# A change to a kernel

A Trainium2 kernel in raw Bass for eight cores. Each change is traced through the code before it is run; then its result is given, and at the end why.

## The inputs

From the reference program:

~~~python
D_MODEL = 1024
BATCH = 16
SEQ = 2048
DEPTH = 1
N_META = 16
D_MIX = D_MODEL
C_CONV = D_MIX // 2
CONV_GROUPS = 8
CONV_WIDTH = 31
GLA_V = D_MIX - C_CONV
GLA_HEADS = 4
GLA_DV = GLA_V // GLA_HEADS
GLA_DK = GLA_DV // 2
GLA_K = GLA_HEADS * GLA_DK
GATE_RANK = 16
GATE_TAU = 16.0
CHUNK = 64
META_PAD = CHUNK - N_META
D_FF = int(math.ceil(D_MODEL * 8 / 3 / 256) * 256)
RMS_EPS = 1e-6
LN_EPS = 1e-5
IN_SPLITS = [C_CONV, C_CONV, GLA_K, GLA_K, GLA_V, GLA_V, GATE_RANK]
D_IN = sum(IN_SPLITS)
kernel_name = "hymba_conformer_conv_gla_hybrid"
def setup_inputs(seed: int = 0) -> dict:
    key = jax.random.key(seed)
    ks = jax.random.split(key, 20)
    n = lambda k, shape, s: jax.random.normal(k, shape, jnp.float32) * s
    return {
        "x": n(ks[0], (BATCH, SEQ, D_MODEL), 1.0),
        "meta_tokens": n(ks[1], (N_META, D_MODEL), 1.0),
        "norm_mix_g": 1.0 + n(ks[2], (DEPTH, D_MODEL), 0.02),
        "w_in": n(ks[3], (DEPTH, D_MODEL, D_IN), D_MODEL ** -0.5),
        "conv_w": n(ks[4], (DEPTH, CONV_WIDTH, C_CONV), CONV_WIDTH ** -0.5),
        "conv_b": n(ks[5], (DEPTH, C_CONV), 0.02),
        "conv_ln_g": 1.0 + n(ks[6], (DEPTH, C_CONV), 0.02),
        "conv_ln_b": n(ks[7], (DEPTH, C_CONV), 0.02),
        "gla_w_gate2": n(ks[8], (DEPTH, GATE_RANK, GLA_K), GATE_RANK ** -0.5),
        "gla_gate_b": n(ks[9], (DEPTH, GLA_K), 0.1),
        "gla_norm_g": 1.0 + n(ks[10], (DEPTH, GLA_DV), 0.02),
        "w_out": n(ks[11], (DEPTH, D_MIX, D_MODEL), D_MIX ** -0.5),
        "norm_ffn_g": 1.0 + n(ks[12], (DEPTH, D_MODEL), 0.02),
        "w_ffn_gate": n(ks[13], (DEPTH, D_MODEL, D_FF), D_MODEL ** -0.5),
        "w_ffn_up": n(ks[14], (DEPTH, D_MODEL, D_FF), D_MODEL ** -0.5),
        "w_ffn_down": n(ks[15], (DEPTH, D_FF, D_MODEL), D_FF ** -0.5),
        "norm_final_g": 1.0 + n(ks[16], (D_MODEL,), 0.02),
    }
~~~

## The kernel

This version passes the check below. Parts that the changes do not touch are left out, as marked.

~~~python
import contextlib
import heapq
import numpy as np
import concourse.bass as bass
import concourse.mybir as mybir
from concourse.bass_utils import run_bass_kernel_spmd
F32 = mybir.dt.float32
BF16 = mybir.dt.bfloat16
I32 = mybir.dt.int32
AF = mybir.ActivationFunctionType
ALU = mybir.AluOpType
AX = mybir.AxisListType
D = 1024
KC = 8
# ... lines 15 to 17 left out
NJ = 22
T = 512
HT = T // 2
# ... lines 21 to 49 left out
class Held(list):
# ... lines 51 to 64 left out
class Meter:
# ... lines 66 to 70 left out
    def __getattr__(self, name):
        def f(*args, **kw):
            o = kw["out"] if "out" in kw else args[0]
            n = 1
            for d in o.shape[1:]:
                n *= d
            if name == "dma_start_transpose":
                self.nbytes += 1.6
                self.cost += 0.5
            elif name == "dma_start":
                big = n * o.shape[0] / 360e3
                self.nbytes += big * (1.6 * 3 if o.shape[0] == 16 else 1.6 * 2 if len(o.shape) > 2 else 4 if o.dtype == F32 else 2 if kw["in_"].dtype == BF16 else 4.2)
                self.cost += 0.6 if len(o.shape) > 2 else 0.4
            elif self.eng == "pe":
                fp = name == "matmul" and kw["lhsT"].dtype == F32
                rows = o.shape[0] if name == "matmul" else 128
                part = min(rows, kw["lhsT"].shape[0]) if name == "matmul" else 128
                if part < 128 and not self.tiled:
                    self.tiled = True
                    self.cost += 0.13
                self.cost += (max(n, 64) / 2400.0 + 0.0024) * (4 if fp else 1) * (part / 128.0)
            elif self.eng == "act":
                self.cost += 0.25 + n / 1400.0 + (0.19 if kw.get("accum_out") is not None else 0.0)
                if kw.get("func") == AF.Ln:
                    self.cost += 1.0
            elif self.eng == "dve":
                if name == "tensor_tensor_scan":
                    self.cost += 0.1 + n * 3.1e-3
                else:
                    if name == "tensor_reduce":
                        n = 512
                    self.cost += 0.16 + n / 960.0 * (0.5 if o.dtype == BF16 and name == "tensor_copy" else 1.0)
            else:
                self.cost += 0.15 + n * (2.5e-3 if o.dtype == F32 or name == "tensor_tensor" else 1.3e-3)
            return None
        return f
class Prog:
    ENGS = ("pe", "act", "dve", "pool", "sp")
# ... lines 109 to 113 left out
    def add(self, eng, fn, R=(), W=(), dkey=None, A=()):
        op = Op(eng, fn, dkey is not None, dkey)
        deps = {}
        for b in R:
            if b.lw is not None:
                deps[id(b.lw)] = b.lw
            if b.psum:
                for r in b.rd:
                    if r.eng != eng:
                        deps[id(r)] = r
        for b in W:
            if b.lw is not None:
                deps[id(b.lw)] = b.lw
            for r in b.rd:
                deps[id(r)] = r
        for b in A:
            for r in b.rd + ([b.lw] if b.lw is not None else []):
                deps[id(r)] = r
        deps.pop(id(op), None)
        op.deps = list(deps.values())
        for b in R:
            b.rd.append(op)
        for b in W:
            b.lw = op
            b.rd = []
        if op.dma:
            self.dcount[dkey] = self.dcount.get(dkey, 0) + 16
            op.dval = self.dcount[dkey]
        op.rank = (self.rank, len(self.all))
        m = Meter(eng)
        if fn is not None:
            fn(m)
        op.cost, op.nbytes = m.cost, m.nbytes
        self.all.append(op)
        return op
# ... lines 149 to 247 left out
def build_program(nseq, seqlen):
    assert seqlen % T == 0
    nblk_seq = seqlen // T
    ntok = nseq * seqlen
    nc = bass.Bass("TRN2", target_bir_lowering=False)
    def din(name, shape, dt=F32):
        return nc.dram_tensor(name, list(shape), dt, kind="ExternalInput").ap()
    xin = din("xin", [ntok, D])
    pre_d = din("pre", [16, D])
    wpack = din("wpack", [N_WT, 128, 2048])
    wglp_d = din("wglp", [128, KC, 32])
    g_mix_d = din("norm_mix_g", [1, D])
    g_ffn_d = din("norm_ffn_g", [1, D])
    g_fin_d = din("norm_final_g", [1, D])
    convw4_d = din("conv_w4", [128, 4, 8, 4, 2])
    cvec_d = din("conv_vecs", [128, 3, 8])
    wg2_d = din("wg2p", [128, 256])
    gb_d = din("gate_b", [128, 2])
    gng_d = din("gla_norm_g", [128, 1])
    out = nc.dram_tensor("out", [ntok, D], F32, kind="ExternalOutput").ap()
    wsc = nc.dram_tensor("wsc", [N_WT, 128, 2048], BF16, kind="Internal").ap()
    vsc = nc.dram_tensor("vsc", [2, 4, 2, 16, 8 * (16 + HT)], BF16, kind="Internal").ap()
    es = contextlib.ExitStack()
    with es:
        def sb(name, shape, dt=F32):
            return es.enter_context(nc.sbuf_tensor(name, list(shape), dt))
        h = [[sb(f"h{s_}_{t}", [128, D]) for t in range(NT)] for s_ in range(NH)]
        xn_tm = [sb(f"xn_tm{i}", [128, D], BF16) for i in range(2)]
        xT = sb("xT", [128, NT, KC, 128], BF16)
        x2T = sb("x2T", [128, NT, KC, 128], BF16)
        yT = sb("yT", [128, KC, T], BF16)
# ... lines 279 to 281 left out
        spb = sb("spb", [128, 2, T])
        csb = sb("csb", [128, 2, T])
        mid = sb("mid", [128, 8])
        emid = sb("emid", [128, 8])
        q_in = sb("q_in", [128, 2, T], BF16)
        k_in = sb("k_in", [128, 2, T], BF16)
# ... lines 288 to 294 left out
        actT = sb("actT", [128, NJ, T], BF16)
        ftmp = [sb(f"ftmp{i}", [128, T]) for i in range(2)]
        mtmp = [sb(f"mtmp{i}", [128, T]) for i in range(2)]
# ... lines 298 to 305 left out
        gfin = sb("gfin", [128, D])
        wcv = sb("wcv", [128, 4, 8, 4, 32], BF16)
        ident = sb("ident", [128, 128], BF16)
        id16 = sb("id16", [128, 16])
        ones = sb("ones", [128, 128])
        par = sb("par", [128, 128])
        par_bf = sb("par_bf", [128, 128], BF16)
        mask = sb("mask", [128, 128])
        wgl = sb("wgl", [128, KC, 32], BF16)
        wg2 = sb("wg2", [128, 256])
        small = sb("small", [128, 27])
        cvec, gb, gng = small[:, 0:24].rearrange("p (k n) -> p k n", k=3), small[:, 24:26], small[:, 26:27]
        def carve(j0, nch, dt):
            v = actT[:, j0:j0 + nch, :].rearrange("p a n -> p (a n)")
            return v.bitcast(F32) if dt == F32 else v
        m_xT = carve(0, 2, BF16).rearrange("p (k n) -> p k n", k=KC)
        m_lrT = carve(2, 1, F32)[:, 0:128]
        m_spb = carve(3, 1, F32).rearrange("p (a n) -> p a n", a=2)
        m_csb = carve(4, 1, F32).rearrange("p (a n) -> p a n", a=2)
        m_kin = carve(5, 1, BF16)[:, 0:256].rearrange("p (a n) -> p a n", a=2)
        m_ktm = carve(6, 1, BF16)[:, 0:256].rearrange("p (a n) -> p a n", a=2)
        m_vtm = carve(7, 1, BF16).rearrange("p (a n) -> p a n", a=2)
        convw4 = carve(8, 1, F32).rearrange("p (c g w a) -> p c g w a", c=4, g=8, w=4)
        identf = carve(9, 1, F32)[:, 0:128]
# ... lines 330 to 334 left out
        def build(wseq):
# ... lines 336 to 347 left out
            BvT = [Buf(f"vT{c}") for c in range(4)]
# ... lines 349 to 354 left out
            Bsp = [Buf(f"sp{hp}") for hp in range(2)]
# ... lines 356 to 366 left out
            Bact = [Buf(f"act{j}") for j in range(NJ)]
# ... lines 368 to 372 left out
            Bc = Buf("const")
# ... lines 374 to 393 left out
            def wissue(r, n, after=(), hold=None):
# ... lines 395 to 397 left out
                if tile in stored:
                    op = P.add("sp", lambda e: e.dma_start(out=dst, in_=wsc[tile]), R=[Bwsc[tile]], W=[B_], dkey=f"wh{sl}")
                    op.rank = (P.rank - 30.0, op.rank[1])
                else:
# ... lines 402 to 406 left out
                    def write(after=()):
                        P.add("sp", lambda e: e.dma_start(out=wsc[tile], in_=dst), R=[B_], A=after, W=[Bwsc[tile]], dkey=f"ws{sl}")
# ... lines 409 to 434 left out
            def cload(dst, src, eng="sp", key=None):
                ncst[0] += 1
                P.add(eng, lambda e: e.dma_start(out=dst, in_=src), W=[Bc2(dst)], dkey=key or ("const" + eng))
# ... lines 438 to 443 left out
            def gain(gt, gd, nm, after=()):
                b = Bgain[id(gt)] = Buf(nm)
                P.add("sp", lambda e: e.dma_start(out=gt[:], in_=gd.partition_broadcast(128)), A=after, W=[b], dkey=nm)
            P.add("dve", lambda e: e.memset(h[2][3][:], 0.0), W=[Bh[2][3]])
            Bpre = Buf("pre")
            P.add("sp", lambda e: e.dma_start(out=h[2][3][56:64, :], in_=pre_d[0:8, :]), A=[Bh[2][3]], W=[Bpre], dkey="pre")
            P.add("sp", lambda e: e.dma_start(out=h[2][3][120:128, :], in_=pre_d[8:16, :]), W=[Bh[2][3]], dkey="h2_3")
            for t in range(NT):
                P.add("sp", lambda e, t=t: e.dma_start(out=h[0][t][:], in_=xin[t * 128:(t + 1) * 128, :]),
                      W=[Bh[0][t]], dkey=f"h0_{t}")
            gain(gmix, g_mix_d, "gm")
            if wseq is not None:
                hold = []
                for r, n in [(1, 0), (1, 1), (1, 2), (1, 3)]:
                    wissue(r, n, after=[Bh[0][1]], hold=held_in)
            cload(wgl[:], wglp_d, eng="pool")
            if wseq is not None:
                for r, n in [(0, 0), (0, 1), (0, 2), (0, 3), (2, 0), (2, 1)]:
                    wissue(r, n, after=[Bh[0][1]], hold=hold)
                for write in hold:
                    write([Bw[NW + 1]])
            cload(wg2[:], wg2_d)
            cload(gb[:], gb_d)
            cload(convw4[:], convw4_d)
            cload(cvec[:], cvec_d)
            cload(gng[:], gng_d)
            Bid = Bc2(0)
            P.add("pool", lambda e: e.memset(identf[:], 0.0), W=[Bid])
            P.add("pool", lambda e: e.affine_select(out=identf[:], in_=identf[:], pattern=[[-1, 128]],
                                                    compare_op=ALU.not_equal, fill=1.0, base=0,
                                                    channel_multiplier=1), R=[Bid], W=[Bid])
            Bmk = Bc2(0)
            P.add("pool", lambda e: e.memset(mask[:], 1.0), W=[Bmk])
            for a in range(2):
# ... lines 478 to 482 left out
            P.add("dve", lambda e: e.tensor_copy(out=ident[:], in_=identf[:]), R=[Bid], W=[Bident])
# ... lines 484 to 486 left out
            def build_par():
                for dst, src, ax in ((id16[:], identf[:].rearrange("p (k a b) -> p a k b", a=16, b=4), AX.XY),
                                     (par2, identf[:].rearrange("p (k a) -> p a k", a=2), AX.X)):
                    P.add("dve", lambda e, dst=dst, src=src, ax=ax: e.tensor_reduce(
                        out=dst, in_=src, axis=ax, op=ALU.add), R=[Bid, Bact[9]], W=[Bpar])
                for dst in (par, par_bf):
                    P.add("dve", lambda e, dst=dst: e.tensor_copy(
                        out=dst[:].rearrange("p (k a) -> p k a", a=2), in_=par2.unsqueeze(1).to_broadcast([128, 64, 2])),
                        R=[Bpar, Bact[9]], W=[Bpar])
            Bpar = Buf("par")
            def build_consts():
                allc = list(cbufs)
                P.add("dve", lambda e: e.tensor_scalar(out=gb[:], in0=gb[:], scalar1=-1.0, scalar2=None, op0=ALU.mult),
                      R=allc + [BvT[2]], W=[Bc])
                P.add("dve", lambda e: e.tensor_scalar(out=cvec[:, 1:3, :], in0=cvec[:, 1:3, :], scalar1=0.5, scalar2=None,
                                                       op0=ALU.mult), R=[Bc], W=[Bc])
                P.add("dve", lambda e: e.tensor_scalar(out=gng[:], in0=gng[:], scalar1=0.5, scalar2=None, op0=ALU.mult),
                      R=[Bc], W=[Bc])
                P.add("dve", lambda e: e.tensor_scalar(out=convw4[:], in0=convw4[:], scalar1=0.5, scalar2=None, op0=ALU.mult),
                      R=[Bc], W=[Bc])
            Bwcv = [Buf(f"wcv{c}") for c in range(4)]
            def build_wcv():
                for c in range(4):
                    for a in range(2):
                        P.add("dve", lambda e, c=c, a=a: e.tensor_tensor(
                            out=wcv[:, c].rearrange("p g w (n a) -> p (g w) n a", a=2)[:, :, :, a],
                            in0=convw4[:, c].rearrange("p g w a -> p (g w) a")[:, :, a:a + 1].to_broadcast([128, 32, 16]),
                            in1=id16[:].unsqueeze(1).to_broadcast([128, 32, 16]), op=ALU.mult),
                            R=[Bc, Bpar, Bact[8]], W=[Bwcv[c]])
            def newton_col(stt, Bst_, scale, eps):
                a, y, b, t_ = stt[:, 1:2], stt[:, 2:3], stt[:, 3:4], stt[:, 4:5]
                P.add("dve", lambda e: e.tensor_scalar(out=a, in0=stt[:, 0:1], scalar1=scale, scalar2=eps,
                                                       op0=ALU.mult, op1=ALU.add), R=[Bst_], W=[Bst_])
                P.add("dve", lambda e: e.tensor_scalar(out=y.bitcast(I32), in0=a.bitcast(I32), scalar1=-0.5,
                                                       scalar2=RSQRT_MAGIC, op0=ALU.mult, op1=ALU.add), R=[Bst_], W=[Bst_])
                P.add("dve", lambda e: e.tensor_scalar(out=b, in0=a, scalar1=-0.5, scalar2=None, op0=ALU.mult),
                      R=[Bst_], W=[Bst_])
                for _ in range(2):
                    P.add("dve", lambda e: e.scalar_tensor_tensor(out=t_, in0=y, scalar=b, in1=y, op0=ALU.mult,
                                                                  op1=ALU.mult), R=[Bst_], W=[Bst_])
                    P.add("dve", lambda e: e.scalar_tensor_tensor(out=y, in0=t_, scalar=1.5, in1=y, op0=ALU.add,
                                                                  op1=ALU.mult), R=[Bst_], W=[Bst_])
                return y
            def newton_row(v, B_, scale, eps):
                a, y, b, t_ = v[1], v[2], v[3], v[4]
                P.add("dve", lambda e: e.tensor_scalar(out=a, in0=v[0], scalar1=scale, scalar2=eps,
                                                       op0=ALU.mult, op1=ALU.add), R=B_, W=B_)
                P.add("dve", lambda e: e.tensor_scalar(out=y.bitcast(I32), in0=a.bitcast(I32), scalar1=-0.5,
                                                       scalar2=RSQRT_MAGIC, op0=ALU.mult, op1=ALU.add), R=B_, W=B_)
                P.add("dve", lambda e: e.tensor_scalar(out=b, in0=a, scalar1=-0.5, scalar2=None, op0=ALU.mult),
                      R=B_, W=B_)
                for _ in range(2):
                    P.add("dve", lambda e: e.tensor_tensor(out=t_, in0=y, in1=y, op=ALU.mult), R=B_, W=B_)
                    P.add("dve", lambda e: e.tensor_tensor(out=t_, in0=t_, in1=b, op=ALU.mult), R=B_, W=B_)
                    P.add("dve", lambda e: e.scalar_tensor_tensor(out=y, in0=t_, scalar=1.5, in1=y, op0=ALU.add,
                                                                  op1=ALU.mult), R=B_, W=B_)
                return y
            def norm(ht, Bht, gt, slot, also=()):
# ... lines 545 to 549 left out
                P.add("dve", lambda e: e.scalar_tensor_tensor(out=xn_tm[i][:], in0=ht[:], scalar=y, in1=gt[:],
                                                              op0=ALU.mult, op1=ALU.mult),
                      R=[Bht, Bs_, Bgain[id(gt)]], W=[Bxn[i]])
                return i
            def scrap(early=False):
                if early:
                    return actT[:, 18:20, :].rearrange("p a n -> p (a n)"), Bact[18:20]
                return yT[:, 4:6, :].rearrange("p a n -> p (a n)"), ByTg
            def norm_stat(ht, Bht, w, slot, early=False):
                junk, Bjunk = scrap(early)
                P.add("act", lambda e: e.activation(out=junk, in_=ht[:], func=AF.Square, accum_out=stb[w][:, 0, slot:slot + 1]),
                      R=[Bht], W=list(Bjunk) + [Bstb[w][slot]])
            def norm_all(w):
                return newton_row([stb[w][:, k, :] for k in range(6)], Bstb[w], 1.0 / D, RMS_EPS)
            def norm_apply(ht, Bht, gt, y, w, slot):
                i = nxt("xn", 2)
                P.add("dve", lambda e: e.scalar_tensor_tensor(out=xn_tm[i][:], in0=ht[:], scalar=y[:, slot:slot + 1], in1=gt[:],
                                                              op0=ALU.mult, op1=ALU.mult),
                      R=[Bht, Bgain[id(gt)]] + Bstb[w], W=[Bxn[i]])
                return i
            def transp(i, dst, Bdst, dma=True):
                if not dma:
                    pt, Bpt = mps()
                    ptb = pt[:].bitcast(BF16).rearrange("p (k n) -> p k n", k=KC)
                    def tr(e):
                        ins = None
                        for kc in range(KC):
                            ins = e.transpose(out=ptb[:, kc, :], in_=xn_tm[i][:, kc * 128:(kc + 1) * 128], identity=ident[:])
                        return ins
                    P.add("pe", tr, R=[Bxn[i], Bident], W=[Bpt])
                    if isinstance(dst, list):
                        for k in range(2):
                            P.add("act", lambda e, k=k: e.activation(out=dst[k], in_=ptb[:, :, k * 64:(k + 1) * 64], func=AF.Copy),
                                  R=[Bpt], W=[Bdst[k]])
                    else:
                        P.add("act", lambda e: e.activation(out=dst, in_=ptb, func=AF.Copy), R=[Bpt], W=[Bdst])
                    return
                if isinstance(dst, list):
# ... lines 588 to 592 left out
            def mm8(pt_ap, lhs, rhs):
                def f(e):
                    ins = None
                    for kc in range(KC):
                        ins = e.matmul(pt_ap, lhsT=lhs(kc), rhs=rhs(kc), start=(kc == 0), stop=(kc == KC - 1))
                    return ins
                return f
            def mixer(bi, row0, first, meta):
# ... lines 601 to 603 left out
                else:
                    Bvtm, Bsc = BvT, Bsp
# ... lines 606 to 610 left out
                def halves(a):
                    return a.rearrange("p (t a m) -> p t a m", a=2, m=64)
                def timed(a):
                    return a.rearrange("p (t m a) -> p t a m", a=2, m=64)
# ... lines 615 to 638 left out
                if meta:
                    @unit(0.6, "mt")
                    def _():
                        transp(norm(h[2][3], Bh[2][3], gmix, 0, [Bpre]), m_xT, Bact[0], False)
                        Bact[1].lw = Bact[0].lw
                for t in range(NT):
                    @unit(0.6, f"xt{t}")
                    def _(t=t):
                        xni[t] = norm_apply(h[hs][t], Bh[hs][t], gmix, stt["n1"], 0, t)
                        a, u = t // 2, t % 2
                        transp(xni[t], [xT[:, 2 * u + k, :, a * 64:(a + 1) * 64] for k in range(2)], [BxT[2 * u + k][a] for k in range(2)],
                               bi > 3)
                pbank = early_ps if bi == 1 else mps
                tbuf = ftm if bi == 1 else mtm
# ... lines 653 to 672 stand in the diff
                for c in range(4):
                    @unit(3.5, f"c{c}")
                    def _(c=c):
                        if c % 2 == 0:
                            wt_g[c // 2] = conv_w[c] if bi == 1 else wget(W_GATE + c // 2, W_VAL + c // 2, r=int(bi < 2))
                            conv_w[c] = wt_g[c // 2]
                        (wg, Bwg), (wv, Bwv) = wt_g[c // 2]
                        wg3 = wg[:].rearrange("p (k n) -> p k n", k=KC)
                        wv3 = wv[:].rearrange("p (k n) -> p k n", k=KC)
                        cs = slice((c % 2) * 128, (c % 2) * 128 + 128)
                        for nm, src, Bsrc, n in streams:
                            pg, Bpg = pbank()
                            P.add("pe", mm8(pg[:, 0:n], lambda kc: wg3[:, kc, cs], lambda kc, src=src: src(kc)),
                                  R=[Bwg] + list(Bsrc), W=[Bpg])
                            th, Bth = tbuf()
                            P.add("act", lambda e, pg=pg, th=th, n=n: e.activation(out=th[:, 0:n], in_=pg[:, 0:n], func=AF.Tanh,
                                                                                  scale=0.5), R=[Bpg], W=[Bth])
                            pv, Bpv = pbank()
                            P.add("pe", mm8(pv[:, 0:n], lambda kc: wv3[:, kc, cs], lambda kc, src=src: src(kc)),
                                  R=[Bwv] + list(Bsrc), W=[Bpv])
                            if nm == "m":
                                P.add("dve", lambda e, pv=pv, th=th: e.scalar_tensor_tensor(
                                    out=vT[:, c, :, 0:16], in0=th[:, 0:128].rearrange("p (a m) -> p a m", a=2)[:, :, 48:64], scalar=1.0,
                                    in1=pv[:, 0:128].rearrange("p (a m) -> p a m", a=2)[:, :, 48:64], op0=ALU.add,
                                    op1=ALU.mult), R=[Bpv, Bth], W=[Bhist[c]])
                            else:
                                for a in range(2):
                                    P.add("dve", lambda e, pv=pv, th=th, a=a: e.scalar_tensor_tensor(
                                        out=vT[:, c, a, 16:16 + HT].rearrange("p (t m) -> p t m", t=NT),
                                        in0=halves(th[:])[:, :, a, :], scalar=1.0, in1=halves(pv[:])[:, :, a, :], op0=ALU.add,
                                        op1=ALU.mult), R=[Bpv, Bth], W=[BvT[c]])
                        if c % 2 == 1 and bi:
                            wdone(wt_g[c // 2])
                for i in range(2):
                    @unit(0.1, f"rep{i}")
                    def _(i=i):
                        c = 2 * i + 1
                        assert all(applied[k] == bi for k in (c - 1, c))
                        eng = "pool" if bi > 1 else "sp"
                        src, Bv, n = vsc[bi % 2], Bvsc[bi % 2], 8 * (16 + HT) - 4
                        for k in (c - 1, c):
                            P.add(eng, lambda e, k=k: e.dma_start(out=src[k].rearrange("a q (g n) -> (q g) a n", g=8), in_=vT[:, k]),
                                  R=[BvT[k], Bhist[k]], W=[Bv[k]], dkey=f"{eng}vs{bi % 2}_{k}")
                        for k in (c - 1, c):
                            rows = src[k].rearrange("a q n -> (a q) n")[:, 1:1 + n]
                            rows = bass.AP(tensor=rows.tensor, offset=rows.offset, ap=[[8 * (16 + HT), 32], [1, 4], [1, n]])
                            P.add(eng, lambda e, k=k, rows=rows: e.dma_start(
                                out=rep[:, k].rearrange("p g n -> p (g n)")[:, 0:n], in_=rows),
                                R=[Bv[k]], A=[Bycv[k], Bysq[k]], W=Brep[k], dkey=f"{eng}rep{k}")
                        if c == 3:
                            P.add("pool", lambda e: e.tensor_copy(out=hist0[:], in_=vT[:, :, :, 0:16]), R=Bhist, W=[Bhist0]) if meta else None
                            P.add("pool", lambda e: e.tensor_copy(out=vT[:, :, :, 0:16], in_=vT[:, :, :, HT:HT + 16]), R=BvT, W=Bhist)
# ... lines 725 to 732 left out
                def _():
                    if meta:
                        gate_z(lambda kc: m_xT[:, kc, :], [Bact[0]], 128, m_lrT, Bact[2], m_spb, [Bact[3], Bact[3]])
                    gate_z(lambda kc: xT[:, :, kc, :], BxTa, T, lrT, Bcs[0], spb, Bsp)
                for t in range(NT):
                    @unit(1.8, f"v{t}")
                    def _(t=t):
                        if t == 0:
                            wt_g["v"] = wget(W_V, W_V + 1)
                        v_tile(lambda kc: xT[:, t, kc, :], BxT[t], v_tm(t), Bvtm[t])
# ... lines 743 to 746 left out
                def _():
                    v_tile(lambda kc: m_xT[:, kc, :], [Bact[0]], m_vtm, Bact[7])
                    wdone(wt_g["v"])
                def v_tile(src, Bsrc, dst, Bdst):
# ... lines 751 to 753 left out
                    P.add("pe", mm8(pv[:], lambda kc: src(kc), lambda kc: ws[kc // 4][:, kc % 4, :]),
                          R=[B0, B1] + list(Bsrc), W=[Bpv])
                    P.add("act", lambda e: e.activation(out=dst, in_=pv[:].rearrange("p (a n) -> p a n", a=2), func=AF.Copy), R=[Bpv], W=[Bdst])
                for i in range(2):
                    @unit(2.0, f"conv{i}")
                    def _(i=i):
# ... lines 760 to 773 left out
                        for c in cp:
                            for dst, Bd, fn in ((ycv[c], Bycv[c], AF.Identity), (ysq[c], Bysq[c], AF.Square)):
                                for r in range(2):
                                    P.add("act", lambda e, c=c, r=r, dst=dst, fn=fn: e.activation(
                                        out=dst[:, r * HT:(r + 1) * HT], in_=pcv[c][0][:, r * HT:(r + 1) * HT], func=fn,
                                        bias=cvec[:, 0, 2 * c + r:2 * c + r + 1]), R=[pcv[c][1], Bc] + Brep[c], W=[Bd])
                def decay(sp, Bsp_, cs, Bcs_, nt):
                    cs4 = cs.rearrange("p a (t n) -> p (a t) n", n=128)
                    mm_, em_ = mid[:, 0:2 * nt], emid[:, 0:2 * nt]
                    sp4 = sp.rearrange("p a (t n) -> p (a t) n", n=128)
                    for i in range(2 * nt):
                        P.add("dve", lambda e, i=i: e.tensor_tensor_scan(
                            out=cs4[:, i, :], data0=ones[:], data1=sp4[:, i, :], initial=0.0,
                            op0=ALU.mult, op1=ALU.add), R=list(Bsp_) + [Bc], W=list(Bcs_))
                    P.add("dve", lambda e: e.tensor_copy(out=mm_.unsqueeze(2), in_=cs4[:, :, 63:64]), R=list(Bcs_), W=[Bmid])
                    P.add("dve", lambda e: e.tensor_tensor(out=cs4, in0=cs4, in1=mm_.unsqueeze(2).to_broadcast([128, 2 * nt, 128]),
                                                           op=ALU.subtract), R=list(Bcs_) + [Bmid], W=list(Bcs_))
                    P.add("act", lambda e: e.activation(out=sp, in_=cs, func=AF.Exp, scale=1.0 / 16), R=list(Bcs_) + list(Bsp_), W=list(Bsp_))
                    P.add("act", lambda e: e.activation(out=cs, in_=cs, func=AF.Exp, scale=-1.0 / 16), R=list(Bcs_), W=list(Bcs_))
                    P.add("act", lambda e: e.activation(out=em_, in_=mm_, func=AF.Exp, scale=-1.0 / 16), R=[Bmid], W=[Bemid])
                @unit(1.0, "decay")
                def _():
                    P.add("act", lambda e: e.activation(out=m_spb, in_=m_spb, func=AF.Ln, bias=1.0), R=[Bact[3]], W=[Bact[3]])
                    P.add("act", lambda e: e.activation(out=spb[:], in_=spb[:], func=AF.Ln, bias=1.0), R=Bsp, W=Bsp)
                    decay(m_spb, [Bact[3]], m_csb, [Bact[4]], 1)
                    decay(spb[:], Bsp, csb[:], Bcs, NT)
                @unit(4.4, "ln")
                def _():
# ... lines 802 to 818 left out
                    P.add("pool", lambda e: e.tensor_tensor(out=ms, in0=ms, in1=mu[:, HT:T], op=ALU.add), R=[Bmu], W=[Bmu])
                    P.add("pe", lambda e: e.matmul(p1[:, 0:HT], lhsT=par[:], rhs=ms, start=True, stop=True), R=[Bmu, Bpar], W=[Bp1])
                    P.add("pe", mm2, R=Bysq + [Bpar], W=[Bp2])
                    P.add("act", lambda e: e.activation(out=ms, in_=p1[:, 0:HT], func=AF.Copy, scale=1.0 / CC), R=[Bp1], W=[Bmu])
                    P.add("act", lambda e: e.activation(out=ss, in_=p1[:, 0:HT], func=AF.Square, scale=1.0 / CC), R=[Bp1], W=[Brs_])
                    P.add("dve", lambda e: e.scalar_tensor_tensor(out=ss, in0=p2[:, 0:HT], scalar=1.0 / CC, in1=ss,
                                                                  op0=ALU.mult, op1=ALU.subtract), R=[Bp2, Brs_], W=[Brs_])
                    if bi:
                        P.add("act", lambda e: e.activation(out=spb[:], in_=spb[:], func=AF.Ln, bias=1.0), R=Bsp, W=Bsp)
                    P.add("act", lambda e: e.activation(out=ss, in_=ss, func=AF.Ln, bias=LN_EPS), R=[Brs_], W=[Brs_])
                    P.add("act", lambda e: e.activation(out=ss, in_=ss, func=AF.Exp, scale=-0.5), R=[Brs_], W=[Brs_])
# ... lines 830 to 832 left out
                if meta:
                    @unit(3.0, "km")
                    def _():
                        wt_g["k"] = wget(W_K, r=2)
                        (wk, Bwk), = wt_g["k"]
                        wk3 = wk[:].rearrange("p (k n) -> p k n", k=KC)
                        for hp in range(2):
                            pk, Bpk = mps()
                            P.add("pe", mm8(pk[:, 0:128], lambda kc, hp=hp: wk3[:, kc, hp * 128:(hp + 1) * 128],
                                            lambda kc: m_xT[:, kc, :]), R=[Bwk, Bact[0]], W=[Bpk])
                            P.add("dve", lambda e, pk=pk, hp=hp: e.tensor_tensor(out=halves(m_kin[:, hp, :]), in0=halves(pk[:, 0:128]),
                                                                                in1=timed(m_spb[:, hp, :]), op=ALU.mult),
                                  R=[Bpk, Bact[3]], W=[Bact[5]])
# ... lines 846 to 852 left out
                        P.add("pe", ktr, R=[Bact[5], Bident], W=[Bpt])
                        P.add("dve", lambda e: e.tensor_copy(out=m_ktm, in_=ptb[:, 0:256].rearrange("p (a n) -> p a n", a=2)),
                              R=[Bpt], W=[Bact[6]])
# ... lines 856 to 865 left out
                        P.add("pe", mmkv, R=[Bact[6], Bact[7]], W=[Bpkv])
                        for hp in range(2):
                            P.add("dve", lambda e, hp=hp: e.tensor_scalar(
                                out=S[:, s0, hp, :], in0=pkv[:, hp * 128:(hp + 1) * 128], scalar1=m_csb[:, hp, 127:128], scalar2=None,
                                op0=ALU.mult), R=[Bpkv, Bact[4]], W=[BS[s0]])
                        P.add("pool", lambda e: e.tensor_copy(out=S0[:], in_=S[:, s0]), R=[BS[s0]], W=[BS0])
                @unit(3.5, "k")
                def _():
# ... lines 874 to 876 left out
                    wk3 = wk[:].rearrange("p (k n) -> p k n", k=KC)
                    for hp in range(2):
                        pk, Bpk = mps()
                        P.add("pe", mm8(pk[:], lambda kc, hp=hp: wk3[:, kc, hp * 128:(hp + 1) * 128], lambda kc: xT[:, :, kc, :]),
                              R=[Bwk] + BxTa, W=[Bpk])
                        P.add("dve", lambda e, pk=pk, hp=hp: e.tensor_tensor(out=halves(k_in[:, hp, :]), in0=halves(pk[:]),
                                                                            in1=timed(spb[:, hp, :]), op=ALU.mult), R=[Bpk] + Bsp, W=[Bk[hp]])
                    wdone(wt_g["k"])
                @unit(3.5, "q")
                def _():
                    wt_g["q"] = wget(W_Q, r=0 if bi else 2)
                    (wq, Bwq), = wt_g["q"]
                    wq3 = wq[:].rearrange("p (k n) -> p k n", k=KC)
                    for hp in range(2):
                        pq, Bpq = mps()
                        P.add("pe", mm8(pq[:], lambda kc, hp=hp: wq3[:, kc, hp * 128:(hp + 1) * 128], lambda kc: xT[:, :, kc, :]),
                              R=[Bwq] + BxTa, W=[Bpq])
                        for a in range(2):
                            P.add("dve", lambda e, pq=pq, hp=hp, a=a: e.scalar_tensor_tensor(
                                out=halves(q_in[:, hp, :])[:, :, a, :], in0=halves(pq[:])[:, :, a, :], scalar=0.125,
                                in1=timed(csb[:, hp, :])[:, :, a, :], op0=ALU.mult, op1=ALU.mult), R=[Bpq, Bcs[hp]], W=[Bq[hp]])
                    wdone(wt_g["q"])
                def ln_apply(c):
# ... lines 900 to 904 left out
                    for src, Bs_, op in ((mu, Bmu, ALU.subtract), (rs, Brs_, ALU.mult)):
                        P.add("dve" if bi == 0 and c % 2 else "pool", lambda e, src=src, op=op: e.tensor_tensor(
                            out=y2, in0=y2, in1=src[:, 0:HT].unsqueeze(1).to_broadcast([128, 2, HT]), op=op),
                            R=[Bycv[c], Bs_], W=[Bycv[c]])
                    for dst, Bd, fn in ((yth[c], Bysq[c], AF.Tanh), (y, Bycv[c], AF.Identity)):
                        for r in range(2):
                            k = 2 * c + r
                            P.add("act", lambda e, r=r, k=k, dst=dst, fn=fn: e.activation(
                                out=dst[:, r * HT:(r + 1) * HT], in_=y[:, r * HT:(r + 1) * HT], func=fn,
                                scale=cvec[:, 1, k:k + 1], bias=cvec[:, 2, k:k + 1]), R=[Bycv[c], Bc], W=[Bd])
                    P.add("dve", lambda e: e.scalar_tensor_tensor(out=ysq[c], in0=yth[c], scalar=1.0, in1=y, op0=ALU.add,
                                                                  op1=ALU.mult), R=[Bycv[c]], W=[Bysq[c]])
                    if c % 2 == 1:
                        cs = slice(c - 1, c + 1)
# ... lines 919 to 965 left out
                def _():
# ... lines 967 to 992 left out
                    for t in range(NT):
                        for hh in range(2):
                            rows = slice(hh * 64, (hh + 1) * 64)
# ... lines 996 to 1028 left out
                def o_tile(t):
# ... lines 1030 to 1046 left out
                    P.add("dve", lambda e: e.tensor_reduce(out=v[0], in_=sq[:].rearrange("p (a n) -> p a n", a=4), axis=AX.X,
# ... lines 1048 to 1050 left out
                    for hd in range(4):
                        hsl = slice(hd * 128, (hd + 1) * 128)
                        P.add("dve", lambda e, hd=hd, hsl=hsl: e.scalar_tensor_tensor(
                            out=y_tm[i][:, hsl], in0=po[:, hsl], scalar=y[:, hd:hd + 1], in1=s_[:, hsl], op0=ALU.mult,
                            op1=ALU.mult), R=[Bpo, Bsto[i]] + Bs_, W=[Bytm[i]])
                def y_tile(t):
# ... lines 1057 to 1066 left out
                    P.add("act", lambda e: e.activation(out=yg, in_=ptb.rearrange("p h (a m) -> p h a m", a=2), func=AF.Copy,
                                                        scale=gng[:, 0:1]), R=[Bpt, Bc], W=[ByTg[t]])
# ... lines 1069 to 1075 left out
                for cb in range(2):
                    for t in range(NT):
                        @unit(1.8, f"out{cb}{t}")
                        def _(cb=cb, t=t):
# ... lines 1080 to 1084 left out
                            P.add("pe", mm8(pt[:], lambda kc: yT[:, kc, t * 128:(t + 1) * 128], lambda kc: ws[kc // 4][:, kc % 4, :]),
# ... lines 1086 to 1112 left out
            def ffn(hs, orow0, firstb, last):
                units = []
                wt = {}
                for j in range(NJ):
                    def gu(j=j):
# ... lines 1118 to 1120 left out
                        wg3 = wg[:].rearrange("p (k n) -> p k n", k=KC)
                        wu3 = wu[:].rearrange("p (k n) -> p k n", k=KC)
                        cs = slice((j % 2) * 128, (j % 2) * 128 + 128)
                        b = 2 * (j % 2)
                        pg, Bpg, pu, Bpu = ps[b], Bps[b], ps[b + 1], Bps[b + 1]
                        if firstb and j < 2:
                            for t in range(NT):
                                for p_, Bp_, w3, Bw_ in ((pg, Bpg, wg3, Bwg), (pu, Bpu, wu3, Bwu)):
                                    P.add("pe", mm8(p_[:, t * 128:(t + 1) * 128], lambda kc, w3=w3: w3[:, kc, cs],
                                                    lambda kc, t=t: x2T[:, t, kc, :]), R=[Bw_, Bx2T[t]], W=[Bp_])
                        else:
                            P.add("pe", mm8(pg[:], lambda kc: wg3[:, kc, cs], lambda kc: x2T[:, :, kc, :]), R=[Bwg] + Bx2T, W=[Bpg])
                            P.add("pe", mm8(pu[:], lambda kc: wu3[:, kc, cs], lambda kc: x2T[:, :, kc, :]), R=[Bwu] + Bx2T, W=[Bpu])
                        th, Bth = ftm()
                        P.add("act", lambda e: e.activation(out=th[:], in_=pg[:], func=AF.Tanh, scale=0.5), R=[Bpg], W=[Bth])
                        P.add("dve", lambda e: e.scalar_tensor_tensor(out=th[:], in0=th[:], scalar=1.0, in1=pg[:], op0=ALU.add,
                                                                      op1=ALU.mult), R=[Bpg, Bth], W=[Bth])
                        P.add("dve", lambda e: e.scalar_tensor_tensor(out=actT[:, j, :], in0=th[:], scalar=0.5, in1=pu[:],
                                                                      op0=ALU.mult, op1=ALU.mult), R=[Bpu, Bth], W=[Bact[j]])
# ... lines 1140 to 1155 left out
                for cb in range(2):
                    if last and cb == 1:
                        continue
                    for s_ in range(6):
                        def down(cb=cb, s_=s_):
                            wt[1] = wget(W_FD + 6 * cb + s_)
                            (wd, Bwd), = wt[1]
                            for t in range(NT):
                                P.add("pe", lambda e, t=t: down_mm(e, wd, t, js_of(s_), 4 * s_),
                                      R=[Bwd] + [Bact[j] for j in js_of(s_)], W=[Bps[t]])
# ... lines 1166 to 1169 left out
                def stat(t):
                    junk, Bjunk = scrap()
                    P.add("act", lambda e: e.activation(out=junk, in_=h[hs][t][:], func=AF.Square, accum_out=stf[:, 0, t:t + 1]),
                          R=[Bh[hs][t]], W=list(Bjunk) + [Bstf[t]])
                def rsq(t0, t1):
                    return newton_row([stf[:, k, t0:t1] for k in range(6)], Bstf[t0:t1], 1.0 / D, RMS_EPS)
                def finish(t0, t1, y):
                    for t in range(t0, t1):
                        ht, Bht = h[hs][t], Bh[hs][t]
                        P.add("dve", lambda e, t=t, ht=ht: e.scalar_tensor_tensor(
                            out=ht[:], in0=ht[:], scalar=y[:, t - t0:t - t0 + 1], in1=gfin[:], op0=ALU.mult, op1=ALU.mult),
                            R=[Bht, Bstf[t], Bgain[id(gfin)]], W=[Bht])
                        P.add("pool" if not last else "sp", lambda e, t=t, ht=ht: e.dma_start(out=out[orow0 + t * 128:orow0 + (t + 1) * 128, :], in_=ht[:]),
# ... lines 1183 to 1189 left out
                def down_last():
                    wds = [wget(W_FD + 6 + s_, r=0 if s_ < NWM else 1)[0] for s_ in range(6)]
                    for t in range(NT):
                        for s_ in range(6):
                            wd, Bwd = wds[s_]
                            P.add("pe", lambda e, t=t, s_=s_, wd=wd: down_mm(e, wd, t, js_of(s_), 4 * s_),
                                  R=[Bwd] + [Bact[j] for j in js_of(s_)], W=[Bps[t]])
# ... lines 1197 to 1203 left out
            blocks = [(s_i * seqlen + b * T, b == 0) for s_i in range(nseq) for b in range(nblk_seq)]
# ... lines 1205 to 1241 left out
        _, wseq = build(None)
        P, _ = build(wseq)
# ... lines 1244 to 1247 left out
        with nc.Block() as blk:
# ... lines 1249 to 1261 left out
            def _(e):
                P.emit("sp", e, esem, dsem)
    return nc
def make_in_maps(inputs, nseq, seqlen, n_cores):
    f = lambda k: np.asarray(inputs[k], np.float32)
    x = np.ascontiguousarray(inputs["x"], dtype=np.float32)
    pre = np.ascontiguousarray(f("meta_tokens").reshape(8, 2, D).transpose(1, 0, 2).reshape(16, D))
    def cols(w, c0, n, k0=0, nk=KC):
        return w[k0 * 128:(k0 + nk) * 128, c0:c0 + n].reshape(nk, 128, n).transpose(1, 0, 2).reshape(128, nk * n)
    def regroup(v):
        return v.reshape(4, 16, 2, 4, -1).transpose(0, 2, 3, 1, 4).reshape(v.shape)
    w_in, w_out = f("w_in")[0], f("w_out")[0]
    w_out = np.concatenate([regroup(w_out[:CC]), w_out[CC:]], axis=0)
    w_fg, w_fu, w_fd = f("w_ffn_gate")[0], f("w_ffn_up")[0], f("w_ffn_down")[0]
    tiles = [cols(w_in, 512, 256), cols(w_in, 768, 256), cols(w_in, 0, 256), cols(w_in, 256, 256),
             cols(w_in, 1024, 256), cols(w_in, 1280, 256),
             cols(w_in, 1536, 512, 0, 4), cols(w_in, 1536, 512, 4, 4),
             cols(w_in, 2048, 512, 0, 4), cols(w_in, 2048, 512, 4, 4)]
    tiles += [cols(w_out, 512 * cb, 512, 4 * k, 4) for cb in range(2) for k in range(2)]
    tiles += [cols(w_fg, 256 * j, 256) for j in range(11)]
    tiles += [cols(w_fu, 256 * j, 256) for j in range(11)]
    wfdp = np.concatenate([w_fd, np.zeros((256, D), np.float32)], axis=0)
    tiles += [cols(wfdp, 512 * cb, 512, 4 * s_, 4) for cb in range(2) for s_ in range(6)]
    wpack = np.ascontiguousarray(np.stack(tiles, 0))
    wglp = np.zeros((128, KC, 32), np.float32)
    wglp[:, :, 0:16] = w_in[:, 2560:2576].reshape(KC, 128, 16).transpose(1, 0, 2)
    wg2 = np.zeros((4, 32, 256), np.float32)
    wg2[:, 0:16, :] = f("gla_w_gate2")[0]
    cw = np.zeros((33, 4, 16, 8), np.float32)
    cw[1:32] = f("conv_w")[0][::-1].reshape(31, 4, 16, 8)
    conv_w4 = np.zeros((2, 16, 4, 4, 8, 4, 2), np.float32)
    for i in range(4):
        for ph in range(2):
            for w in range(4):
                for a in range(2):
                    conv_w4[ph, :, 3 - i, :, :, w, a] = cw[8 * w + 2 * i + 1 - ph + a].transpose(1, 0, 2)
    conv_w4 = conv_w4.reshape(128, 4, 8, 4, 2)
    vecs = np.stack([np.repeat(regroup(f(k)[0]).reshape(8, 64).T, 2, axis=0) for k in ("conv_b", "conv_ln_g", "conv_ln_b")], axis=1)
    common = {
        "pre": pre,
        "wpack": wpack,
        "wglp": wglp,
        "norm_mix_g": f("norm_mix_g").reshape(1, D),
        "norm_ffn_g": f("norm_ffn_g").reshape(1, D),
        "norm_final_g": f("norm_final_g").reshape(1, D),
        "conv_w4": conv_w4,
        "conv_vecs": np.ascontiguousarray(vecs),
        "wg2p": np.ascontiguousarray(wg2.reshape(128, 256)),
        "gate_b": np.ascontiguousarray(f("gla_gate_b")[0].reshape(2, 128).T),
        "gla_norm_g": f("gla_norm_g").reshape(128, 1),
    }
    maps = []
    for c in range(n_cores):
        m = dict(common)
        m["xin"] = np.ascontiguousarray(x[c * nseq:(c + 1) * nseq].reshape(-1, HT, 2, D).transpose(0, 2, 1, 3)).reshape(
            nseq * seqlen, D)
        maps.append(m)
    return maps
def kernel(**inputs):
    x = inputs["x"]
    bsz, seqlen, _ = x.shape
# ... lines 1323 to 1325 left out
    res = run_bass_kernel_spmd(nc, in_maps, core_ids=list(range(N_CORES)))
    outs = [np.asarray(r["out"], dtype=np.float32).reshape(-1, 2, HT, D).transpose(0, 2, 1, 3).reshape(nseq, seqlen, D)
            for r in res.results]
    return np.concatenate(outs, axis=0)
~~~

## The check

Each version is built for the chip and then run in the instruction-level simulator with its race detector on. The run must end, and the outputs must be finite and agree with the reference within bounds. A version can fail by a data race, a semaphore race, a deadlock, NaN or inf, wrong values, a read of memory that it has not written, or a refusal by the build. The simulator fills memory that was never written with NaN and refuses most reads of bytes that still belong to an earlier tile. The race detector takes semaphore waits and drains, with what follows from them, as order. Queue order serves between TensorE's matmuls and transposes, except in the row-tile case below; on another engine it does not order a compute instruction's write after an earlier compute instruction's read, whatever the distance. It also counts as data races, when nothing orders them, two engines on one PSUM bank and 32-partition quadrant, reads included; two matmuls from different row tiles of one tiling mode into one bank and quadrant; and two Pool instructions in which different Q7 cores both read or both write the same 16 partitions, the cores being counted from each operand's start partition. A wait on an engine's compute instruction covers its earlier compute instructions. Most reads of SBUF or PSUM bytes last written under another tensor's name are refused, padding included.

## Change 1, to the kernel above

~~~diff
--- before.py
+++ after.py
@@ -653,20 +653,31 @@
                 streams = ([("m", lambda kc: m_xT[:, kc, :], [Bact[0]], 128)] if meta else []) + [("x", lambda kc: xT[:, :, kc, :], BxTa, T)]
                 def gate_z(src, Bsrc, n, lr, Blr_, sp, Bsp_):
                     pl, Bpl = pbank()
+                    w = n // 4
                     def mml(e):
                         ins = None
                         for kc in range(KC):
-                            g = kc % 4
-                            ins = e.matmul(pl[g * 32:(g + 1) * 32, 0:n], lhsT=wgl[:, kc, :], rhs=src(kc),
-                                           start=(kc < 4), stop=(kc >= 4))
+                            for g in range(4):
+                                ins = e.matmul(pl[g * 32:(g + 1) * 32, 0:w], lhsT=wgl[:, kc, :], rhs=part(src(kc), g),
+                                               start=(kc == 0), stop=(kc == KC - 1))
                         return ins
+                    def part(a, g):
+                        return a[:, g, :] if n == T else a[:, g * w:(g + 1) * w]
                     P.add("pe", mml, R=list(Bsrc) + [Bc], W=[Bpl])
-                    P.add("act", lambda e: e.activation(out=lr[:, 0:n], in_=pl[:, 0:n], func=AF.Copy), R=[Bpl], W=[Blr_])
+                    P.add("act", lambda e: e.activation(out=lr[:, 0:w], in_=pl[:, 0:w], func=AF.Copy), R=[Bpl], W=[Blr_])
+                    pzs = [pbank(), pbank()]
+                    def mmz(e):
+                        ins = None
+                        for k in range(2):
+                            for g in range(4):
+                                hp = (g + k) % 2
+                                ins = e.matmul(pzs[hp][0][:, g * w:(g + 1) * w],
+                                               lhsT=wg2[g * 32:(g + 1) * 32, hp * 128:(hp + 1) * 128],
+                                               rhs=lr[g * 32:(g + 1) * 32, 0:w], start=True, stop=True)
+                        return ins
+                    P.add("pe", mmz, R=[Blr_, Bc], W=[pzs[0][1], pzs[1][1]])
                     for hp in range(2):
-                        pz, Bpz = pbank()
-                        P.add("pe", lambda e, pz=pz, hp=hp: e.matmul(
-                            pz[:, 0:n], lhsT=wg2[:, hp * 128:(hp + 1) * 128], rhs=lr[:, 0:n], start=True, stop=True),
-                            R=[Blr_, Bc], W=[Bpz])
+                        pz, Bpz = pzs[hp]
                         P.add("act", lambda e, pz=pz, hp=hp: e.activation(
                             out=timed(sp[:, hp, 0:n]), in_=halves(pz[:, 0:n]), func=AF.Exp, scale=-1.0, bias=gb[:, hp:hp + 1]),
                             R=[Bpz, Bc], W=[Bsp_[hp]])
~~~

### Trace

1. The diff is one hunk inside `gate_z`, in five parts.
- `w = n // 4`: 128 for the main stream (n = T = 512), 32 for the meta stream (n = 128).
- `mml`: from 8 matmuls, K-chunks spread over four partition groups, to 32 matmuls into `pl[g*32:(g+1)*32, 0:w]`, token quarter g on group g, `start=(kc == 0)`. New helper `part`.
- The ScalarE copy narrows from `0:n` to `0:w` on `pl` and `lr`.
- `pzs = [pbank(), pbank()]` and `mmz`: 8 matmuls with K = 32, operands `wg2[g*32:(g+1)*32, ...]` and `lr[g*32:(g+1)*32, 0:w]`, issued as one op with `W=[pzs[0][1], pzs[1][1]]`.
- The two K = 128 matmuls into `pz` are removed; the Exp activations read `pzs[hp]`.

2. Shapes in `mml`. `wgl` is [128, 8, 32] bf16, so `lhsT=wgl[:, kc, :]` gives K = 128, M = 32. Main stream: `src(kc)` is `xT[:, :, kc, :]`, shape [128, NT, 128]. NT is not printed; the old rhs had to fill 512 columns, so NT = 4, and `a[:, g, :]` is [128, 128], equal to w. Meta stream: `m_xT[:, kc, :]` is [128, 128] and `a[:, g*32:(g+1)*32]` is [128, 32], equal to w = 32. `part` is defined after `mml` but before `P.add("pe", mml, ...)` calls it through the Meter. Output starts are partitions 0, 32, 64, 96, which the Trainium skill, TensorE: Matmul & The Clock Gate, lists as the legal tile positions. Shapes agree.

3. Accumulation in `mml`. Do four open groups in one bank clear each other's written-bits? kc = 0: g = 0..3 each carry `start=True` and write partitions 0-31, 32-63, 64-95, 96-127. kc = 3: all four add. kc = 7: all four add with `stop=True`. The Trainium skill, PSUM — Partial Sum Buffer, states that the first-matmul flag clears the bank only on the quadrants the matmul writes, so each group has its own quadrant and one start. All 32 matmuls use rows 0-127 of the array, so they differ in column tile only, and queue order holds between them. Group g ends with the full 1024-term projection of token quarter g: 16 real rows and 16 zero rows from the zero columns of `wglp`.

4. The copy. `in_=pl[:, 0:w]` covers 128 partitions by w columns, all written in step 3. `R=[Bpl]` waits for the op whose returned instruction is the last matmul. `W=[Blr_]` is unchanged. `mmz` reads `lr[g*32:(g+1)*32, 0:w]`, the exact bytes written by the copy under the same name, after `R=[Blr_, Bc]`. Columns w..n-1 of `lr` are no longer read by the printed lines. No unwritten read arises here.

5. Values in `mmz`. `wg2[:, 0:16, :] = f("gla_w_gate2")[0]` repeats the gate matrix in each 32-row group with rows 16-31 zero. The old matmul summed four partial projections over K = 128; the new one takes group g alone, which now holds the whole projection for its tokens. Output columns `g*w:(g+1)*w` are the positions that token quarter g held in the old `0:n` order: tile t = g for the main stream, columns 32g..32g+31 for meta. Coverage: k = 0 writes (g, hp) = (0,0), (1,1), (2,0), (3,1); k = 1 writes (0,1), (1,0), (2,1), (3,0). All eight pairs appear once. Several `start=True` matmuls in one bank clear bits and leave data, and nothing accumulates. The arithmetic equals the old one.

6. Operands of `mmz`. lhsT and rhs both start at partition 32g, both fp32 (`wg2` is declared F32, `m_lrT` is carved as F32; the declaration of `lrT` is left out). M = 128, output start partition 0, at most 128 fp32 columns. The row position 0/32/64/96 matches the operand start, as the TensorE page requires. A start at 96 on the input side is new in this function; the page lists it as legal.

7. Bank allocation. `pbank()` is called twice before any use, and both buffers stand in `W`, so `mmz` waits for the earlier writers and readers of both banks. The rotation of `mps` and `early_ps` is left out; the number and order of calls per `gate_z` stay at three. Even if `pl`'s bank returned as one of `pzs`, its reader, the copy, precedes `mmz` through `Blr_`.

8. Row tiles and banks in `mmz`. With K = 32 and operands at partition 32g, matmul g runs on row tile g. With M = 128 every matmul writes all four quadrants of its bank. In issue order, with A = `pzs[0]` and B = `pzs[1]`, meta call first (w = 32):
- i0: k=0, g=0, row tile 0, bank A, columns 0:32
- i1: g=1, row tile 1, bank B, columns 32:64
- i2: g=2, row tile 2, bank A, columns 64:96
- i3: g=3, row tile 3, bank B, columns 96:128
- i4: k=1, g=0, row tile 0, bank B, columns 0:32
- i5: g=1, row tile 1, bank A, columns 32:64
- i6: g=2, row tile 2, bank B, columns 64:96
- i7: g=3, row tile 3, bank A, columns 96:128

Is anything placed between i0 and i2? They are row tiles 0 and 2 of the same 32-row, 128-column mode, both into bank A on the same quadrants. The eight matmuls are issued inside one function given to a single `P.add("pe", mmz, ...)`; `deps` is computed once for the op, and the function holds no wait and no drain, and returns only the last instruction. Queue order is all that lies between them. The alternation `hp = (g + k) % 2` separates neighbours i0/i1, i1/i2 and i2/i3 only; i3 and i4 are adjacent and both write bank B from row tiles 3 and 0. The Trainium skill, PSUM — Partial Sum Buffer, states that different row tiles cannot access one bank at the same time, that software has to synchronise them, and that disjoint columns of the same bank and quadrant still collide. The TensorE page adds that matmuls on distinct row groups start a few nanoseconds apart and overlap, so i0 to i3 are in flight together. The check counts exactly this pair as a data race and excludes queue order across row tiles. Each bank receives four unordered writers from four row tiles.

9. Remaining places. The Exp activations have `R=[Bpz, Bc]`; the last writer of both buffers is `mmz`, whose signal sits on i7, and matmuls complete in program order by the TensorE page. ScalarE therefore reads either bank only after TensorE has finished with both. The removed matmuls carried `R=[Blr_, Bc], W=[Bpz]`, and `mmz` carries the same set. Semaphore counts come from code that is left out; one PE op replaces two. No SBUF is added.

10. Weighing. Shapes, accumulation, values and cross-engine order close in steps 2 to 7 and 9. The one open risk ahead of the run is a build refusal of an fp32 K = 32 operand at partition 96, which no printed line or skill statement points to. The fault of step 8 does not depend on the schedule: it lies inside one op and is met in the first `gate_z` call, at i2 against i0 in bank A. The forecast is a data race, a PSUM bank conflict between row tiles.

Verdict before the run: it fails with a data race (chance of passing: 7 in 100).

### Result

The version failed with a data race.

~~~text
PsumBankConflict: PSUM bank conflict (core 0): PE WRITE(ps6) and the earlier PE WRITE(ps6) both use PSUM bank 6, partitions 0-31, and nothing orders them: the earlier instruction is PE instruction #201 and engine PE is only synchronized with PE instructions through #200. PSUM collision: two Tensor Engine matmuls from different row tiles (stationary operands at SBUF partitions 0 and 64, tiling mode 32x128) write the same PSUM bank quadrant (partitions 0-127 and 0-127) without ordering. The PE array runs different row tiles of one tiling mode concurrently; on trn2 this is NRT error 1004 (PSUM_COLLISION) at 4 or more fp32 columns per matmul and silently wrong sums at 1-2 columns.
Prior Instruction I-271 :  PE Matmult out=[dt.float32@ps6_set:[[512, 128], [1, 32]]] in=[dt.float32@actT_set+512:[[5632, 32], [1, 32]], dt.float32@wg2_set:[[256, 32], [1, 128]]] start_tensor_calc=True stop_tensor_calc=True tile_size=(32, 128) tile_position=(0, 0) 
Current Instruction I-273 :  PE Matmult out=[dt.float32@ps6_set+64:[[512, 128], [1, 32]]] in=[dt.float32@actT_set+360960:[[5632, 32], [1, 32]], dt.float32@wg2_set+16384:[[256, 32], [1, 128]]] start_tensor_calc=True stop_tensor_calc=True tile_size=(32, 128) tile_position=(64, 0) 
~~~

## Trying a fix

Step 8 found this fault: instructions I-271 and I-273 are its i0 and i2, row tiles 0 and 64 writing ps6 in the first `mmz`, with only queue order between them. The repair must give each bank one row tile, or put a read between two tiles' uses of it.

~~~diff
--- before.py
+++ after.py
@@ -666,20 +666,24 @@
                     P.add("pe", mml, R=list(Bsrc) + [Bc], W=[Bpl])
                     P.add("act", lambda e: e.activation(out=lr[:, 0:w], in_=pl[:, 0:w], func=AF.Copy), R=[Bpl], W=[Blr_])
-                    pzs = [pbank(), pbank()]
-                    def mmz(e):
-                        ins = None
-                        for k in range(2):
-                            for g in range(4):
-                                hp = (g + k) % 2
-                                ins = e.matmul(pzs[hp][0][:, g * w:(g + 1) * w],
+                    def zout(hp, g):
+                        v = timed(sp[:, hp, 0:n])
+                        return v[:, g, :, :] if n == T else v[:, 0, g // 2, (g % 2) * w:(g % 2 + 1) * w]
+                    def zin(pz, hp):
+                        v = pz[:, hp * w:(hp + 1) * w]
+                        return halves(v)[:, 0, :, :] if n == T else v
+                    for g in range(4):
+                        pz, Bpz = pbank()
+                        def mmz(e, g=g, pz=pz):
+                            ins = None
+                            for hp in range(2):
+                                ins = e.matmul(pz[:, hp * w:(hp + 1) * w],
                                                lhsT=wg2[g * 32:(g + 1) * 32, hp * 128:(hp + 1) * 128],
                                                rhs=lr[g * 32:(g + 1) * 32, 0:w], start=True, stop=True)
-                        return ins
-                    P.add("pe", mmz, R=[Blr_, Bc], W=[pzs[0][1], pzs[1][1]])
-                    for hp in range(2):
-                        pz, Bpz = pzs[hp]
-                        P.add("act", lambda e, pz=pz, hp=hp: e.activation(
-                            out=timed(sp[:, hp, 0:n]), in_=halves(pz[:, 0:n]), func=AF.Exp, scale=-1.0, bias=gb[:, hp:hp + 1]),
-                            R=[Bpz, Bc], W=[Bsp_[hp]])
+                            return ins
+                        P.add("pe", mmz, R=[Blr_, Bc], W=[Bpz])
+                        for hp in range(2):
+                            P.add("act", lambda e, pz=pz, hp=hp, g=g: e.activation(
+                                out=zout(hp, g), in_=zin(pz, hp), func=AF.Exp, scale=-1.0, bias=gb[:, hp:hp + 1]),
+                                R=[Bpz, Bc], W=[Bsp_[hp]])
                 for c in range(4):
                     @unit(3.5, f"c{c}")
~~~

Each `mmz` now stays in one row tile and one bank, in columns 0 to 2w, at most 256. If the rotation returns a bank, its `Bpz` makes the next writer wait for the Exp reads. The meta stream writes 32-token pieces of the timed view. Calls of `pbank` rise from three to five, which shifts a left-out rotation, and eight activations replace two; that shift and the slicing are the small remaining risks. Chance of passing: 85 in 100.

The patched version passed the check.

The run confirms that the four row tiles no longer meet in a bank unordered, and that the values agree with the reference; the patched version was not run on a chip. The demand for a read between two tiles' uses of a bank was too strict: any wait that orders the later row tile's matmul after the earlier one serves. The patch cures the fault and keeps both packings. It gives up the single eight-matmul op and one Exp over all tokens per `hp`. How far row tiles still overlap depends on the left-out rotation behind `pbank`. No other printed place needs mending.

## Why change 1 failed

The deciding rule comes from the Trainium skill, PSUM — Partial Sum Buffer: different row tiles may not use one bank at once, and software must order them. Before the change every matmul in `gate_z` had K = 128, over all array rows, so no two row tiles met in a bank.

A chip would be harmed too: the page gives error 1004 from 4 fp32 columns, and these write 32 (not run).

The trace in hindsight. Step 8 decided it, and the fault showed in the meta call, as forecast.

One clause of step 8 is false: the alternation separates "i0/i1, i1/i2 and i2/i3 only". It also separates i4/i5, i5/i6 and i6/i7, six of seven adjacent pairs; i3/i4 is the exception. That pair is the same fault and is gone from the patched version.

Step 8 took it that the left-out `P.emit` adds no wait inside an op; the message agrees. Steps 2, 6 and 7 rested on left-out lines (NT, `lrT`, bank rotation). Step 10's doubt is settled: the build accepted the fp32 operand at partition 96. The failing run compared no values, but the patched version keeps `mml` and the token quarters of step 5 and agrees with the reference.

To carry over. When a change splits a matmul into slices with K below 128 at different operand start partitions, list the row tile and PSUM bank of every matmul in the op, and in any op that no wait orders against it, and compare all pairs, not just neighbours. Two row tiles of one tiling mode that share a bank and quadrant need a wait or an explicit drain between them, or separate banks, even at disjoint columns.
